# A change to a kernel

A Trainium2 kernel in raw Bass. Each change is traced through the code before it is run; then its result is given, and at the end why.

## The inputs

From the reference program:

~~~python
D_MODEL = 1024
BATCH = 1
SEQ = 256
DEPTH = 1
GRID_W = 64
N_DIFF_HEADS = 4
DIFF_HEAD_DIM = 64
DIFF_V_DIM = 2 * DIFF_HEAD_DIM
ROPE_THETA = 500000.0
ROPE_DIM = DIFF_HEAD_DIM // 4
Q_BLOCK = 128
N_NA_HEADS = 8
NA_HEAD_DIM = 64
NA_KR_MAX = 8
NA_KC = 16
A_QK_W = N_DIFF_HEADS * 2 * DIFF_HEAD_DIM
A_V_W = N_DIFF_HEADS * DIFF_V_DIM
B_W = N_NA_HEADS * NA_HEAD_DIM
IN_W = 2 * A_QK_W + A_V_W + 3 * B_W + 2 * D_MODEL
PEER_HEADS = 8
PEER_N_KEYS = 128
PEER_N_EXPERTS = PEER_N_KEYS * PEER_N_KEYS
PEER_QUERY_DIM = 256
PEER_TOPK = 16
PEER_TOKEN_BLOCK = 128
EPS = 1e-6
kernel_name = "hybrid_diffattn_natten_peer_block"
_drawn_inputs = setup_inputs
def setup_inputs(seed: int = 0) -> dict:
    key = jax.random.key(seed)
    ks = jax.random.split(key, 20)
    f32 = jnp.float32
    nrm = lambda k, shape, scale: jax.random.normal(k, shape, f32) * scale
    return {
        "x": nrm(ks[0], (BATCH, SEQ, D_MODEL), 1.0),
        "w_in": nrm(ks[1], (DEPTH, D_MODEL, IN_W), D_MODEL ** -0.5),
        "w_proj_a": nrm(ks[2], (DEPTH, A_V_W, D_MODEL), A_V_W ** -0.5),
        "w_proj_b": nrm(ks[3], (DEPTH, B_W, D_MODEL), B_W ** -0.5),
        "w_out": nrm(ks[4], (DEPTH, D_MODEL, D_MODEL), D_MODEL ** -0.5),
        "norm_mix": 1.0 + nrm(ks[5], (DEPTH, D_MODEL), 0.02),
        "norm_ffn": 1.0 + nrm(ks[6], (DEPTH, D_MODEL), 0.02),
        "norm_final": 1.0 + nrm(ks[7], (D_MODEL,), 0.02),
        "lambda_q1": nrm(ks[8], (DEPTH, DIFF_HEAD_DIM), 0.1),
        "lambda_k1": nrm(ks[9], (DEPTH, DIFF_HEAD_DIM), 0.1),
        "lambda_q2": nrm(ks[10], (DEPTH, DIFF_HEAD_DIM), 0.1),
        "lambda_k2": nrm(ks[11], (DEPTH, DIFF_HEAD_DIM), 0.1),
        "diff_subln": 1.0 + nrm(ks[12], (DEPTH, DIFF_V_DIM), 0.02),
        "na_rpb": nrm(ks[13], (DEPTH, N_NA_HEADS, 2 * NA_KR_MAX - 1, 2 * NA_KC - 1), 0.1),
        "peer_w_query": nrm(ks[14], (DEPTH, D_MODEL, PEER_HEADS * PEER_QUERY_DIM), D_MODEL ** -0.5),
        "peer_sub_keys": nrm(ks[15], (DEPTH, PEER_HEADS, 2, PEER_N_KEYS, PEER_QUERY_DIM // 2), (PEER_QUERY_DIM // 2) ** -0.5),
        "peer_u": nrm(ks[16], (DEPTH, PEER_N_EXPERTS, D_MODEL), D_MODEL ** -0.5),
        "peer_v": nrm(ks[17], (DEPTH, PEER_N_EXPERTS, D_MODEL), 0.5),
    }
def setup_inputs(seed=0):
    import zlib
    import numpy as np
    out = dict(_drawn_inputs(seed))
    spreads = {}
    factors = {'norm_final': 2.866, 'lambda_k1': 4.413, 'lambda_q2': 4.713}
    for name, (base, spread) in spreads.items():
        noise = np.random.default_rng([zlib.crc32(name.encode()), seed]).standard_normal(out[name].shape)
        drawn = base * np.exp(spread * noise) if base else spread * noise
        out[name] = __import__('jax').numpy.asarray(drawn.astype(out[name].dtype))
    for name, factor in factors.items():
        out[name] = (out[name] * factor).astype(out[name].dtype)
    return out
~~~

## The kernel

This version passes the check below. Parts that the changes do not touch are left out, as marked.

~~~python
from contextlib import ExitStack
import numpy as np
import concourse.bass as bass
from concourse import mybir
F32 = mybir.dt.float32
F32R = mybir.dt.float32r
U32 = mybir.dt.uint32
ALU = mybir.AluOpType
ACT = mybir.ActivationFunctionType
AX_X = mybir.AxisListType.X
P = 128
T = 256
TB = T // P
D = 1024
C = D // P
DH = 64
HA = 4
HB = 8
GRID_W, KC, KR_MAX = 64, 16, 8
ROWS = T // GRID_W
PH, NK, TOPK = 8, 128, 16
HP = PH * 2
EPS = 1e-6
LAM_INIT = 0.8 - 0.6 * float(np.exp(-0.0))
SCALE = DH ** -0.5
SINK = -3.0e38
MASKED = -1.0e30
T_QA, T_KA, T_VA = 0, HA, 2 * HA
T_QB = 3 * HA
T_KB, T_VB = T_QB + 4, T_QB + 8
T_GATE = T_QB + 12
T_PROJ = T_GATE + 16
T_OUT = T_PROJ + C
T_QUERY = T_OUT + C
T_U = T_QUERY + HP
NE_TILES = NK
T_V = T_U + NE_TILES
T_END = T_V + NE_TILES
RAW = 4
RING = 4
STORE_LAG = 5
LEAD = 3
UNROLL = 8
UNITS_A, UNITS_B = 8, 8
SLOT_A, SLOT_B = T_QB, T_GATE + 1
DVE_FRONT = ((RAW, T_QB), (T_GATE + 12, T_QUERY + 1))
ROTATE_AT = {2: 0, 3: 1, 4: 2, 5: 3, 6: 4, 7: 5, 9: 6, 11: 7}
RCOL_AT = 6
GTOK = 4
GSUB = 2
G_STEPS = T // GTOK
G_FIRST = 39
G_LAST = G_FIRST + (G_STEPS - 1) // 3 * 4 + (G_STEPS - 1) % 3
HOTS = 3
DVE_LO = 18
EXP_AT = 20
TURN_AT = 37
LO_LEAD = 2
SCAN_LAG = 6
TINY = 1.0e-30
SHORT_X, SHORT_Y = 4, 4
N_CAND = SHORT_X * TOPK + (TOPK - SHORT_X) * SHORT_Y
def g_step_at(i):
    at = i - G_FIRST
    if at < 0 or at % 4 == 3:
        return None
    k = at // 4 * 3 + at % 4
    return k if k < G_STEPS else None
CONST = {}
# ... lines 70 to 73 left out
N_CONST = _at
def unit_slot(n):
    return SLOT_A + n if n < UNITS_A else SLOT_B + n - UNITS_A
def units_at(slot, lag):
    return [n for n in range(UNITS_A + UNITS_B) if unit_slot(n) + lag == slot]
def token_pair(t):
    return T_VA <= t < T_QB or T_VB <= t < T_GATE
def bank_of(t):
    return (t // 2) % 2 if token_pair(t) else t % 2
def last_use(t):
    return max((x for x in range(t) if bank_of(x) == bank_of(t)), default=None)
def evac_engine(t):
    dve = lambda x: T_QB <= x < T_VB or T_GATE <= x < T_U
    same = [x for x in range(t + 1) if dve(x) == dve(t)]
    return dve(t), len(same)
def act_takings(t):
    return sum(not evac_engine(x)[0] for x in range(t))
def build(nc, stream, vrows, const, cols, keys, bias, lamv, gfin, h1_dram, a_dram, out):
    with ExitStack() as top:
        def psum(name, shape):
            return top.enter_context(nc.psum_tensor(name, shape, F32))
        def sem(name):
            return top.enter_context(nc.semaphore(name))
        def sbs(stack, name, shape, dt=F32):
            return stack.enter_context(nc.sbuf_tensor(name, shape, dt))
        raw = [sbs(top, f"raw{s}", [P, C, P]) for s in range(RAW)]
        whis = sbs(top, "whis", [P, RING, C, P], F32R)
        wlos = sbs(top, "wlos", [P, RING, C, P], F32R)
        whi = [whis[:, s] for s in range(RING)]
        wlo = [wlos[:, s] for s in range(RING)]
# ... lines 104 to 153 left out
        G = sbs(top, "G", [P, T, NK])
# ... lines 155 to 173 left out
        def K(name):
            a, b = CONST[name]
            return cst[:, a:b]
        ident = K("ident")
        pO = [psum("pO0", [P, 512]), psum("pO1", [P, 512])]
        pSS = psum("pSS", [P, 2, 512])
        pS = [pSS[:, 0, :], pSS[:, 1, :]]
# ... lines 181 to 183 left out
        pM = [psum("pM0", [P, 512]), psum("pM1", [P, 512])]
        acc = [pT, [pM[0][:], pM[1][:]]]
        raw_landed = [sem(f"raw_landed{s}") for s in range(RAW)]
        x_landed = [sem("x_landed0"), sem("x_landed1")]
        gains_landed = sem("gains_landed")
        const_landed = sem("const_landed")
        ones_ready = sem("ones_ready")
        squares_dve = sem("squares_dve")
        bias_landed = sem("bias_landed")
        keys_landed = sem("keys_landed")
        hi_ready = sem("hi_ready")
        lo_ready = sem("lo_ready")
        tile_done = sem("tile_done")
        evac_act = sem("evac_act")
        evac_dve = sem("evac_dve")
        dve_order = sem("dve_order")
        squares = sem("squares")
        ssq_done = sem("ssq_done")
        meansq = sem("meansq")
# ... lines 203 to 210 left out
        lam_sums = sem("lam_sums")
        lam_exps = sem("lam_exps")
        gain_hi = sem("gain_hi")
        gain_lo = sem("gain_lo")
        rot_done = sem("rot_done")
        roped = sem("roped")
        bias_masked = sem("bias_masked")
# ... lines 218 to 224 left out
        pv_done = sem("pv_done")
        pv_taken = sem("pv_taken")
# ... lines 227 to 234 left out
        m_hi = sem("m_hi")
        m_lo = sem("m_lo")
# ... lines 237 to 263 left out
        block = top.enter_context(nc.Block())
        @block.sync
        def _(sp):
            half = C // 2
            sp.dma_start(raw[0][:], stream[0]).then_inc(raw_landed[0], 16)
            sp.dma_start(col[:], cols).then_inc(gains_landed, 16)
            for q in range(2):
                sp.dma_start(xT[:, q * half:(q + 1) * half, :], const["xT"][:, q * half:(q + 1) * half, :]).then_inc(x_landed[q], 16)
            sp.dma_start(raw[1][:], stream[1]).then_inc(raw_landed[1], 16)
            sp.dma_start(rtmp[:, :, 0:2 * DH], lamv.to_broadcast([P, 2, 2 * DH])).then_inc(const_landed, 16)
            sp.dma_start(cst[:], const["cst"]).then_inc(const_landed, 16)
            for t in range(2, RAW):
                sp.dma_start(raw[t][:], stream[t]).then_inc(raw_landed[t], 16)
            sp.dma_start(iota, const["count"]).then_inc(const_landed, 16)
            def load(t, s, row):
                sp.wait_ge(lo_ready, t - RAW + 1)
                sp.dma_start(raw[s][:], row).then_inc(raw_landed[s], 16)
            for t in range(RAW, 2 * RAW):
                load(t, t % RAW, stream[t])
# ... lines 283 to 293 left out
            def store(i, s2):
                sp.wait_ge(evac_act, i + (act_takings(T_U) + 1))
                sp.dma_start(a_dram[i] if isinstance(i, int) else a_dram[bass.ds(i, 1)], ast[s2][:]).then_inc(a_stored[s2], 16)
# ... lines 297 to 309 left out
            def load_v(i, s):
                row = vrows[i] if isinstance(i, int) else vrows[bass.ds(i, 1)]
                sp.wait_ge(lo_ready, i + (T_V - RAW + 1))
                sp.dma_start(raw[s][:], row).then_inc(raw_landed[s], 16)
            def load_a(i, s):
                sp.wait_ge(w_ready, i - 3)
                sp.dma_start(aring[s][:], a_dram[bass.ds(i, 1)] if not isinstance(i, int) else a_dram[i]).then_inc(a_landed[s], 16)
# ... lines 317 to 339 left out
        def _(pool):
            pool.memset(ones[:], 1.0).then_inc(ones_ready, 1)
            def low(t, s):
                pool.wait_ge(hi_ready, t + 1)
                pool.tensor_tensor(wlo[s], raw[s][:], whi[s].bitcast(F32), ALU.subtract).then_inc(lo_ready, 1)
            pool.wait_ge(lo_ready, 1)
            for t in range(1, RAW):
                low(t, t % RING)
            pool.wait_ge(lo_ready, T_QB)
            for t in range(T_QB, T_GATE + 12):
                low(t, t % RING)
            pool.wait_ge(lo_ready, T_QUERY + 1)
            for t in range(T_QUERY + 1, T_U + DVE_LO):
                low(t, t % RING)
        @block.scalar
        def _(act):
            def hi(t, s, turn):
                act.wait_ge(raw_landed[s], turn * 16)
                if not (isinstance(t, int) and t < RING):
                    act.wait_ge(tile_done, t - RING + 1)
                act.activation(whi[s], raw[s][:], ACT.Copy).then_inc(hi_ready, 1)
            def landings(t):
                return t // RAW + 1
            def hi_at(t):
                if t < T_END:
                    hi(t, t % RING, landings(t))
            def gained_hi(gain0, c):
                act.activation((yhi if gain0 else xhi)[:, c, :], xT[:, c, :], ACT.Copy, scale=col[:, gain0 + c:gain0 + c + 1]).then_inc(gain_hi, 1)
            def rms_root(k):
                act.wait_ge(meansq, k)
                act.activation(rstd[:], rstd[:], ACT.Sqrt).then_inc(root, 1)
            def normed_hi(c):
                act.wait_ge(normed, c + 1)
                act.activation(xhi[:, c, :], gates[:, c, :], ACT.Copy).then_inc(norm_hi, 1)
            def tanh_gate(j):
                act.wait_ge(evac_dve, evac_engine(T_GATE + j)[1])
                act.activation(gates[:, j, :], gates[:, j, :], ACT.Tanh, scale=0.5).then_inc(gated, 1)
            act.preload_act_table(ACT.Sqrt)
            hi_at(0)
            act.wait_ge(gains_landed, 16)
            for c in range(C):
                act.wait_ge(x_landed[c // (C // 2)], 16)
                gained_hi(0, c)
            hi_at(1)
            act.activation(gates[:, 0:C // 2, :], xT[:, 0:C // 2, :], ACT.Square).then_inc(squares, 1)
            hi_at(2)
            hi_at(3)
            rms_root(1)
            act.wait_ge(lam_sums, 1)
            act.activation(lam[:, 2:4], lam[:, 0:2], ACT.Exp).then_inc(lam_exps, 1)
            for k in range(T_PROJ):
                if k:
                    hi_at(k + LEAD)
                if k < T_VA:
                    act.wait_ge(tile_done, k + 1)
                    act.activation(qkT[:, k, :], pO[k % 2][:, 0:T], ACT.Copy).then_inc(evac_act, 1)
                elif token_pair(k) and k % 2:
                    act.wait_ge(tile_done, k + 1)
                    if k == T_VA + 1:
                        act.wait_ge(rcol_ready, 1)
                    v = k - 1 - T_VA if k < T_QB else k - 1 - T_VB + HA
                    for b in range(TB):
                        last = act.activation(vtok[:, b, v:v + 2, :], pO[bank_of(k)][:, b * 2 * P:(b + 1) * 2 * P].rearrange("p (v n) -> p v n", v=2),
                                              ACT.Copy, scale=rcol[:, b:b + 1])
                    last.then_inc(evac_act, 2)
                if k > T_GATE:
                    tanh_gate(k - 1 - T_GATE)
                for n in units_at(k, 0):
                    act.wait_ge(max_ready, n + 1)
                    if n >= 2:
                        if n - 2 < UNITS_A:
# ... lines 411 to 438 left out
            def take_scores(hp):
                act.wait_ge(key_scores, hp + 1)
                act.activation(sc[:, :, hp, :], pS[hp % 2][:, 0:TB * NK].rearrange("p (b k) -> p b k", b=TB), ACT.Copy).then_inc(sbank_taken, 1)
# ... lines 442 to 450 left out
            def gelu(i):
                act.wait_ge(tile_done, T_U + i + 1)
                if i >= 2:
                    act.wait_ge(a_stored[i % 2], 16 * (i // 2))
                act.activation(ast[i % 2][:], pO[i % 2][:, 0:T], ACT.Gelu).then_inc(evac_act, 1)
            def low_hots(u):
                act.wait_ge(hots_ready, u + 1)
                last = None
                for tok in range(GSUB):
                    at = u * GSUB + tok
                    last = act.activation(ghot[:, u % HOTS, tok, 1, :], ghot[:, u % HOTS, tok, 0, :].bitcast(F32), ACT.Copy,
                                          scale=routeT[:, 2, at:at + 1])
                last.then_inc(low_hots_ready, 1)
# ... lines 464 to 482 left out
            def w_hi(i, s):
                act.wait_ge(w_ready, i + 1)
                if not (isinstance(i, int) and i < 2):
                    act.wait_ge(tile_done, i + (T_V - 1))
                act.activation(ghi[s % 2][:], wfull[s % 2][:], ACT.Copy).then_inc(ghi_ready, 1)
# ... lines 488 to 499 left out
            def half_sum(j):
                act.wait_ge(h2_ready, j + 1)
                if j >= 2:
                    act.wait_ge(fin_sum, j - 1)
                act.activation(fsq[:, (j % 2) * 512:(j % 2 + 1) * 512], htok[:, j // 2, (j % 2) * 512:(j % 2 + 1) * 512], ACT.Square,
                               accum_out=fin[:, j:j + 1]).then_inc(fin_sum, 1)
            def fin_rms(b):
                act.wait_ge(fin_ms, b + 1)
                act.activation(fin[:, 6 + b:7 + b], fin[:, 4 + b:5 + b], ACT.Sqrt, scale=1.0 / D).then_inc(fin_root, 1)
# ... lines 509 to 515 left out
        def _(dve):
            order = [0]
            def mark(ins):
                order[0] += 1
                ins.then_inc(dve_order, 1)
                return order[0]
            def link(ins):
                dve.wait_ge(dve_order, mark(ins))
            def low_w(t):
                dve.wait_ge(hi_ready, t + 1)
                dve.tensor_tensor(wlo[t % RING], raw[t % RING][:], whi[t % RING].bitcast(F32), ALU.subtract).then_inc(lo_ready, 1)
            def low_front(t):
                for first, stop in DVE_FRONT:
                    if first <= t < stop:
                        if t == first:
                            dve.wait_ge(lo_ready, first)
                        low_w(t)
            def gained_low(gain0, c):
                done = (C if gain0 else 0) + c + 1
                dve.wait_ge(gain_hi, done)
                hi, lo = (yhi, ylo) if gain0 else (xhi, xlo)
                dve.scalar_tensor_tensor(lo[:, c, :], xT[:, c, :], col[:, gain0 + c:gain0 + c + 1], hi[:, c, :].bitcast(F32),
                                         ALU.mult, ALU.subtract).then_inc(gain_lo, 1)
            def rms(k):
                dve.wait_ge(ssq_done, k)
                dve.tensor_scalar(rstd[:], pM[0][:, 0:T], 1.0 / D, EPS, ALU.mult, ALU.add).then_inc(meansq, 1)
                dve.wait_ge(root, k)
                dve.reciprocal(rstd[:], rstd[:]).then_inc(rstd_ready, 1)
                dve.wait_ge(rstd_ready, k)
            def normed_full(gain0, c):
                dve.scalar_tensor_tensor(gates[:, c, :], xT[:, c, :], col[:, gain0 + c:gain0 + c + 1], rstd[:],
                                         ALU.mult, ALU.mult).then_inc(normed, 1)
            def normed_low(c):
                dve.wait_ge(normed, c + 1)
                dve.wait_ge(norm_hi, c + 1)
                dve.tensor_tensor(xlo[:, c, :], gates[:, c, :], xhi[:, c, :].bitcast(F32), ALU.subtract).then_inc(norm_lo, 1)
            low_w(0)
            dve.wait_ge(gains_landed, 16)
            for c in range(C):
                dve.wait_ge(x_landed[c // (C // 2)], 16)
                gained_low(0, c)
            dve.tensor_tensor(gates[:, C // 2:C, :], xT[:, C // 2:C, :], xT[:, C // 2:C, :], ALU.mult).then_inc(squares_dve, 1)
            dve.wait_ge(const_landed, 16 * 3)
            for m in range(2):
                link(dve.tensor_tensor(mtmp[:, m, 0:DH], rtmp[:, m, 0:DH], rtmp[:, m, DH:2 * DH], ALU.mult))
            dve.tensor_reduce(lam[:, 0:2], mtmp[:, :, 0:DH], AX_X, ALU.add).then_inc(lam_sums, 1)
            rms(1)
            def lambda_rest():
                dve.wait_ge(lam_exps, 1)
                link(dve.tensor_tensor(lam[:, 4:5], lam[:, 3:4], lam[:, 2:3], ALU.subtract))
                link(dve.tensor_scalar(lam[:, 5:6], lam[:, 4:5], -LAM_INIT, None, ALU.add))
                link(dve.tensor_scalar(lam[:, 6:7], col[:, 2 * C:2 * C + 1], 1.0 - LAM_INIT, None, ALU.mult))
            def take_turned(n):
                if n >= 2:
                    dve.wait_ge(pv_done, n - 1)
                dve.wait_ge(probs_turned, n + 1)
                w = T if n < UNITS_A else 2 * T
                dve.tensor_copy(probT[:, n % 2, 0:w], pT[n % 2][:, 0:w]).then_inc(turned_taken, 1)
            def take_pv(n):
                dve.wait_ge(pv_done, n + 1)
                if n < UNITS_A:
                    h, b = n % HA, n // HA
                    dve.tensor_copy(oA[:, b, h, :], pM[n % 2][:, 0:P]).then_inc(pv_taken, 1)
                else:
                    h, b = (n - UNITS_A) % HA, (n - UNITS_A) // HA
                    dve.tensor_tensor(oB[:, b, h, :].rearrange("p (m v) -> p m v", m=2),
                                      pM[n % 2][:, 0:P].rearrange("p (m v) -> p m v", m=2),
                                      rz[:, n, :].unsqueeze(2).to_broadcast([P, 2, DH]), ALU.mult).then_inc(pv_taken, 1)
            def y_parts(j):
                half, b = j // 2, j % 2
                dve.wait_ge(y_turned, j + 1)
                if j:
                    dve.wait_ge(y_lo, j)
                src = pT[j % 2].rearrange("p (h t) -> p h t", h=HA)
                if half == 0:
                    dve.tensor_scalar(yf[:], src, lam[:, 6:7], None, ALU.mult).then_inc(y_full, 1)
                else:
                    dve.tensor_copy(yf[:], src).then_inc(y_full, 1)
                dve.wait_ge(y_full, j + 1)
                dve.wait_ge(y_hi, j + 1)
                at = (slice(None), slice(half * HA, (half + 1) * HA), slice(b * P, (b + 1) * P))
                dve.tensor_tensor(ylo[at], yf[:], yhi[at].bitcast(F32), ALU.subtract).then_inc(y_lo, 1)
            bview = biasm[:].rearrange("p b h (r c) -> p b (h r) c", c=GRID_W)
            tables = mfull
            def rope(r):
                if r % HA == 0:
                    scale = SCALE if r < HA else 1.0
                    dve.scalar_tensor_tensor(tables[:, 0, :], K("cos"), scale, rstd[:], ALU.mult, ALU.mult)
                    link(dve.scalar_tensor_tensor(tables[:, 1, :], K("sin"), scale, rstd[:], ALU.mult, ALU.mult))
                dve.wait_ge(evac_act, r + 1)
                dve.tensor_tensor(rtmp[:, 0, :], qkT[:, r, :], tables[:, 0, :], ALU.mult)
                dve.wait_ge(rot_done, r + 1)
                link(dve.tensor_tensor(rtmp[:, 1, :], pM[r % 2][:, 0:T], tables[:, 1, :], ALU.mult))
                dve.tensor_tensor(qkT[:, r, :], rtmp[:, 0, :], rtmp[:, 1, :], ALU.add).then_inc(roped, 1)
                dve.wait_ge(roped, r + 1)
            for k in range(T_PROJ + 1):
                if k == 0:
                    lambda_rest()
                if k < T_PROJ:
                    low_front(k + LEAD)
                if k in ROTATE_AT:
                    rope(ROTATE_AT[k])
                if k == RCOL_AT:
                    dve.wait_ge(rstd_turned, 1)
                    dve.tensor_copy(rcol[:], pTT[:, :, 0:1].rearrange("p b o -> p (b o)")).then_inc(rcol_ready, 1)
                if T_QB <= k < T_VB or T_GATE <= k < T_PROJ:
                    dve.wait_ge(tile_done, k + 1)
                    taken = qkT[:, k - T_QB + 8, :] if k < T_VB else gates[:, k - T_GATE, :]
                    dve.tensor_tensor(taken, pO[k % 2][:, 0:T], rstd[:], ALU.mult).then_inc(evac_dve, 1)
                for n in units_at(k, 1):
                    dve.wait_ge(exp_done, 2 * (n + 1))
                    if n < UNITS_A:
                        link(dve.reciprocal(rz[:, n, :], zs[:, n, :]))
                        link(dve.tensor_tensor(rz[:, n, 1:2], rz[:, n, 1:2], lam[:, 5:6], ALU.mult))
                        if n >= 2:
                            dve.wait_ge(probs_turned, n - 1)
                        link(dve.tensor_scalar(rtmp[:, 0, :], prob[:, n % 2, 1, :], rz[:, n, 1:2], None, ALU.mult))
                        dve.scalar_tensor_tensor(dif[:, n % 2, :], prob[:, n % 2, 0, :], rz[:, n, 0:1], rtmp[:, 0, :],
                                                 ALU.mult, ALU.add).then_inc(dif_ready, 1)
                        dve.wait_ge(dif_ready, n + 1)
                    else:
                        link(dve.reciprocal(rz[:, n, :], zs[:, n, :]))
                for n in units_at(k, 0):
# ... lines 639 to 641 left out
                    else:
# ... lines 643 to 647 left out
                        dve.scalar_tensor_tensor(prob[:, n % 2, :, :], pSS[:, :, 0:T], SCALE,
                                                 biasm[:, b, 2 * h:2 * h + 2, :], ALU.mult, ALU.add).then_inc(scores_taken, 1)
                        dve.wait_ge(scores_taken, n - UNITS_A + 1)
                        dve.tensor_reduce(nmx[:, n, :], prob[:, n % 2, :, :], AX_X, ALU.max, negate=True).then_inc(max_ready, 1)
                for n in units_at(k, 2):
                    take_turned(n)
                for n in units_at(k, 3):
                    take_pv(n)
                if T_VA <= k < T_VA + TB * ROWS:
                    part = k - T_VA
                    dve.wait_ge(bias_landed, 16)
                    view = bview[:, part // ROWS, (part % ROWS) * HB:(part % ROWS + 1) * HB, :]
                    dve.tensor_tensor(view, view, K("mask").unsqueeze(1).to_broadcast([P, HB, GRID_W]), ALU.add).then_inc(bias_masked, 1)
                if k == T_GATE - 1:
                    dve.wait_ge(pv_taken, UNITS_A)
                    flat = oA[:].rearrange("p b h v -> p (b h) v")
                    sq = gates[:, 0:4, :].rearrange("p a b -> p (a b)").rearrange("p (u v) -> p u v", v=P)
# ... lines 665 to 711 left out
            def best_keys(hp):
                dve.wait_ge(sbank_taken, hp + 1)
                return top16_both([top_v[:, b, hp, :] for b in range(TB)], [top_i[:, b, hp, :] for b in range(TB)],
                                  [sc[:, b, hp, :] for b in range(TB)], [scm[:, b, :] for b in range(TB)])
# ... lines 716 to 807 left out
            def add_low(k):
                dve.wait_ge(g_copied, k + 1)
                at = G[:, k * GTOK:(k + 1) * GTOK, :]
                dve.tensor_tensor(at, pG[k % 2][:].rearrange("p b (t h i) -> p (b t) h i", t=GSUB, h=2)[:, :, 1], at, ALU.add).then_inc(gbanks_free, 1)
            def weights(i, s, turn):
                dve.wait_ge(a_landed[s], turn * 16)
                mine = G[:, :, i:i + 1] if isinstance(i, int) else G[:, :, bass.ds(i, 1)]
                dve.tensor_tensor(wfull[s % 2][:], aring[s][:], mine.rearrange("p t o -> p (t o)"), ALU.mult).then_inc(w_ready, 1)
            def low(i, s):
                dve.wait_ge(w_ready, i + 1)
                dve.wait_ge(ghi_ready, i + 1)
                dve.tensor_tensor(glo[s % 2][:], wfull[s % 2][:], ghi[s % 2][:].bitcast(F32), ALU.subtract).then_inc(glo_ready, 1)
            def v_low(i, s):
                dve.wait_ge(hi_ready, i + (T_V + 1))
                dve.tensor_tensor(wlo[s], raw[s][:], whi[s].bitcast(F32), ALU.subtract).then_inc(lo_ready, 1)
            def next_parts(i, s, turn):
                dve.wait_ge(glo_ready, i + 1)
                if not isinstance(i, int) or i + 2 < NE_TILES:
                    weights(i + 2, (s + 2) % 4, turn)
                low(i + 1, s + 1)
                if not isinstance(i, int) or i + LEAD < NE_TILES:
                    v_low(i + LEAD, (s + LEAD) % RING)
# ... lines 830 to 857 left out
            def residual(j):
                b, q = j // 2, j % 2
                dve.wait_ge(acc_done, j + 1)
                part = htok[:, b, q * 512:(q + 1) * 512]
                dve.tensor_tensor(part, acc[b][q], part, ALU.add).then_inc(h2_ready, 1)
            def whole_sum(b):
                dve.wait_ge(fin_sum, 2 * b + 2)
                dve.scalar_tensor_tensor(fin[:, 4 + b:5 + b], fin[:, 2 * b:2 * b + 1], D * EPS, fin[:, 2 * b + 1:2 * b + 2],
                                         ALU.add, ALU.add).then_inc(fin_ms, 1)
            def inverse(b):
                dve.wait_ge(fin_root, b + 1)
                link(dve.reciprocal(fin[:, 8 + b:9 + b], fin[:, 6 + b:7 + b]))
            def rows_out(j):
                b, q = j // 2, j % 2
                dve.wait_ge(h2_ready, j + 1)
                part = htok[:, b, q * 512:(q + 1) * 512]
                dve.scalar_tensor_tensor(part, part, fin[:, 8 + b:9 + b], gf[:, q * 512:(q + 1) * 512], ALU.mult, ALU.mult).then_inc(out_ready, 1)
# ... lines 875 to 885 left out
            rows_out(3)
        @block.tensor
        def _(pe):
            def split_product(dst, terms, arriving=None):
                last = None
                for c, (sh, sl, mh, ml) in enumerate(terms):
                    if arriving is not None:
                        pe.wait_ge(arriving[0], arriving[1] + c + 1)
                    for q, (st, mv) in enumerate(((sh, mh), (sh, ml), (sl, mh))):
                        last = pe.matmul(dst, st, mv, start=(c == 0 and q == 0), stop=(c == len(terms) - 1 and q == 2))
                return last
            def tile_wait(t):
                pe.wait_ge(lo_ready, t + 1)
                if last_use(t) is not None:
                    by_dve, count = evac_engine(last_use(t))
                    pe.wait_ge(evac_dve if by_dve else evac_act, count)
            def tile(s, bank, mh, ml, arriving=None):
                return split_product(pO[bank][:, 0:T], [(whi[s][:, c, :], wlo[s][:, c, :], mh[:, c, :], ml[:, c, :]) for c in range(C)], arriving)
            def token_tiles(s, bank):
                last = None
                for b in range(TB):
                    tok = slice(b * P, (b + 1) * P)
                    last = split_product(pO[bank][:, b * 2 * P:(b + 1) * 2 * P],
                                         [(xhi[:, c, tok], xlo[:, c, tok], whis[:, s:s + 2, c, :], wlos[:, s:s + 2, c, :]) for c in range(C)])
                return last
            def square_sum(c, sem, count):
                pe.wait_ge(sem, count)
                ins = pe.matmul(pM[0][:, 0:T], ones[:], gates[:, c, :], start=c == 0, stop=c == C - 1)
                if c == C - 1:
                    ins.then_inc(ssq_done, 1)
            def rotate(k):
                pe.wait_ge(evac_act, k + 1)
                if k >= 2:
                    pe.wait_ge(roped, k - 1)
                pe.matmul(pM[k % 2][:, 0:T], K("rot"), qkT[:, k, :], start=True, stop=True).then_inc(rot_done, 1)
# ... lines 921 to 983 left out
                for h in range(HA):
                    last = pe.transpose(pT[j % 2][:, h * P:(h + 1) * P], src[:, b, h, :], ident)
                last.then_inc(y_turned, 1)
            for k in range(T_PROJ):
                if token_pair(k):
                    if k % 2 == 0:
                        tile_wait(k)
                    else:
                        pe.wait_ge(lo_ready, k + 1)
                        token_tiles(k % RING - 1, bank_of(k)).then_inc(tile_done, 2)
                else:
                    tile_wait(k)
                    tile(k % RING, bank_of(k), xhi, xlo, (gain_lo, 0) if k == 0 else None).then_inc(tile_done, 1)
                if k == 0:
                    pe.wait_ge(ones_ready, 1)
                    for c in range(C):
                        square_sum(c, squares if c < C // 2 else squares_dve, 1)
                    pe.wait_ge(const_landed, 16 * 3)
                if k in ROTATE_AT:
                    rotate(ROTATE_AT[k])
# ... lines 1004 to 1021 left out
            for k in range(T_PROJ, T_OUT):
                tile_wait(k)
                s = k % RING
                for half in range(2):
                    last = split_product(pO[k % 2][:, half * T:(half + 1) * T],
                                         [(whi[s][:, c, :], wlo[s][:, c, :], yhi[:, c, :], ylo[:, c, :]) for c in range(half * HA, (half + 1) * HA)])
                last.then_inc(tile_done, 1)
            for k in range(T_OUT, T_QUERY):
                tile_wait(k)
                tile(k % RING, k % 2, mhi, mlo, (m_lo, 0) if k == T_OUT else None).then_inc(tile_done, 1)
                if k >= T_OUT + 2:
                    square_sum(k - T_OUT - 2, squares, 1 + k - T_OUT - 1)
            square_sum(C - 2, squares, 1 + C - 1)
            def score_keys(hp):
                if hp == 0:
                    pe.wait_ge(keys_landed, 16)
                if hp >= 2:
                    pe.wait_ge(sbank_taken, hp - 1)
                pe.wait_ge(evac_dve, evac_engine(T_QUERY + hp)[1])
                last = None
                for b in range(TB):
                    last = pe.matmul(pS[hp % 2][:, b * NK:(b + 1) * NK], qp[:, hp, b * P:(b + 1) * P], keysT[:, hp, :], start=True, stop=True)
                last.then_inc(key_scores, 1)
            for k in range(T_QUERY, T_U):
                tile_wait(k)
                tile(k % RING, k % 2, yhi, ylo, (gain_lo, C) if k == T_QUERY else None).then_inc(tile_done, 1)
                j = k - T_QUERY
                if j == 0:
                    square_sum(C - 1, squares, 1 + C)
# ... lines 1051 to 1060 left out
            def g_tokens(k, p):
                u = k * 2 + p
                pe.wait_ge(hots_ready, u + 1)
                pe.wait_ge(low_hots_ready, u + 1)
                last = None
                for tok in range(GSUB):
                    last = pe.matmul(pG[k % 2][:, p, tok * 2 * P:(tok + 1) * 2 * P], hot1[:, u % HOTS, tok, :],
                                     ghot[:, u % HOTS, tok].rearrange("p h i -> p (h i)"), start=True, stop=True)
                last.then_inc(g_done, 1)
            def turn_route(b):
                last = None
                for a in range(3):
                    last = pe.transpose(pM[b][:, a * P:(a + 1) * P], route[:, b, a].rearrange("p h k -> p (h k)"), ident)
                last.then_inc(route_turned, 1)
# ... lines 1075 to 1123 left out
    def put(name, a):
        c[:, CONST[name][0]:CONST[name][1]] = a
# ... lines 1126 to 1128 left out
    half = rope // 2
# ... lines 1130 to 1148 left out
def kernel(x, w_in, w_proj_a, w_proj_b, w_out, norm_mix, norm_ffn, norm_final,
# ... lines 1150 to 1153 left out
    def tiles(w):
        w = np.asarray(w)
        return w.reshape(C, P, -1, P).transpose(2, 1, 0, 3)
    w_proj = np.concatenate([np.asarray(w_proj_a)[0], np.asarray(w_proj_b)[0]], axis=0)
    stream = np.concatenate([tiles(np.asarray(w_in)[0]), tiles(w_proj), tiles(np.asarray(w_out)[0]),
                             tiles(np.asarray(peer_w_query)[0]), tiles(np.asarray(peer_u)[0].T)], axis=0)
    vrows = np.asarray(peer_v)[0].reshape(NE_TILES, P, C, P)
    xT = np.asarray(x)[0].T.reshape(C, P, T).transpose(1, 0, 2)
    cols = np.concatenate([np.asarray(norm_mix)[0].reshape(C, P).T, np.asarray(norm_ffn)[0].reshape(C, P).T,
                           np.asarray(diff_subln)[0].reshape(P, 1)], axis=1)
    keys = np.asarray(peer_sub_keys)[0].reshape(HP, NK, P).transpose(2, 0, 1)
    tok = np.arange(T)
# ... lines 1166 to 1169 left out
    count = np.broadcast_to(np.arange(P, dtype=np.float32), (P, P))
    nc = bacc.Bacc("TRN2", target_bir_lowering=False, num_devices=1)
    arrays, aps = {}, {}
    for name, a in (("stream", stream), ("vrows", vrows), ("xTin", xT), ("consts", constants()), ("count", count), ("cols", cols),
# ... lines 1174 to 1176 left out
        aps[name] = nc.dram_tensor(f"in_{name}", a.shape, mybir.dt.from_np(a.dtype), kind="ExternalInput").ap()
    h1_dram = nc.dram_tensor("h1_scratch", (P, TB, D), F32).ap()
    a_dram = nc.dram_tensor("a_scratch", (NE_TILES, P, T), F32).ap()
    out = nc.dram_tensor("out_0", (P, TB, D), F32, kind="ExternalOutput").ap()
# ... lines 1181 to 1186 left out
~~~

## The check

Each version is built for the chip and then run in the instruction-level simulator with its race detector on. The run must end, and the outputs must be finite and agree with the reference within bounds. A version can fail by a data race, a semaphore race, a deadlock, NaN or inf, wrong values, a read of memory that it has not written, or a refusal by the build. The simulator fills memory that was never written with NaN and refuses most reads of bytes that still belong to an earlier tile. The race detector takes semaphore waits and drains, with what follows from them, as order. Queue order serves between TensorE's matmuls and transposes, except in the row-tile case below; on another engine it does not order a compute instruction's write after an earlier compute instruction's read, whatever the distance. It also counts as data races, when nothing orders them, two engines on one PSUM bank and 32-partition quadrant, reads included; two matmuls from different row tiles of one tiling mode into one bank and quadrant; and two Pool instructions in which different Q7 cores both read or both write the same 16 partitions, the cores being counted from each operand's start partition. A wait on an engine's compute instruction covers its earlier compute instructions. Most reads of SBUF or PSUM bytes last written under another tensor's name are refused, padding included.

## Change 1, to the kernel above

~~~diff
--- before.py
+++ after.py
@@ -43,8 +43,9 @@
 UNROLL = 8
 UNITS_A, UNITS_B = 8, 8
 SLOT_A, SLOT_B = T_QB, T_GATE + 1
-DVE_FRONT = ((RAW, T_QB), (T_GATE + 12, T_QUERY + 1))
-ROTATE_AT = {2: 0, 3: 1, 4: 2, 5: 3, 6: 4, 7: 5, 9: 6, 11: 7}
+DVE_FRONT = (1, T_QUERY + 1)
+ROTATE_AT = {r + 3: r for r in range(2 * HA)}
+WARM = 8
 RCOL_AT = 6
 GTOK = 4
 GSUB = 2
@@ -184,11 +185,12 @@
         pM = [psum("pM0", [P, 512]), psum("pM1", [P, 512])]
         acc = [pT, [pM[0][:], pM[1][:]]]
         raw_landed = [sem(f"raw_landed{s}") for s in range(RAW)]
-        x_landed = [sem("x_landed0"), sem("x_landed1")]
+        x_landed = [sem(f"x_landed{q}") for q in range(4)]
         gains_landed = sem("gains_landed")
         const_landed = sem("const_landed")
         ones_ready = sem("ones_ready")
         squares_dve = sem("squares_dve")
+        squares_added = sem("squares_added")
         bias_landed = sem("bias_landed")
         keys_landed = sem("keys_landed")
         hi_ready = sem("hi_ready")
@@ -264,16 +266,16 @@
         block = top.enter_context(nc.Block())
         @block.sync
         def _(sp):
-            half = C // 2
+            def load_x(q):
+                sp.dma_start(xT[:, 2 * q:2 * q + 2, :], const["xT"][:, 2 * q:2 * q + 2, :]).then_inc(x_landed[q], 16)
             sp.dma_start(raw[0][:], stream[0]).then_inc(raw_landed[0], 16)
-            sp.dma_start(col[:], cols).then_inc(gains_landed, 16)
-            for q in range(2):
-                sp.dma_start(xT[:, q * half:(q + 1) * half, :], const["xT"][:, q * half:(q + 1) * half, :]).then_inc(x_landed[q], 16)
-            sp.dma_start(raw[1][:], stream[1]).then_inc(raw_landed[1], 16)
+            load_x(1)
+            load_x(3)
+            for t in range(1, 3):
+                sp.dma_start(raw[t][:], stream[t]).then_inc(raw_landed[t], 16)
+            sp.dma_start(cst[:], const["cst"]).then_inc(const_landed, 16)
+            sp.dma_start(raw[3][:], stream[3]).then_inc(raw_landed[3], 16)
             sp.dma_start(rtmp[:, :, 0:2 * DH], lamv.to_broadcast([P, 2, 2 * DH])).then_inc(const_landed, 16)
-            sp.dma_start(cst[:], const["cst"]).then_inc(const_landed, 16)
-            for t in range(2, RAW):
-                sp.dma_start(raw[t][:], stream[t]).then_inc(raw_landed[t], 16)
             sp.dma_start(iota, const["count"]).then_inc(const_landed, 16)
             def load(t, s, row):
                 sp.wait_ge(lo_ready, t - RAW + 1)
@@ -342,12 +344,6 @@
             def low(t, s):
                 pool.wait_ge(hi_ready, t + 1)
                 pool.tensor_tensor(wlo[s], raw[s][:], whi[s].bitcast(F32), ALU.subtract).then_inc(lo_ready, 1)
-            pool.wait_ge(lo_ready, 1)
-            for t in range(1, RAW):
-                low(t, t % RING)
-            pool.wait_ge(lo_ready, T_QB)
-            for t in range(T_QB, T_GATE + 12):
-                low(t, t % RING)
             pool.wait_ge(lo_ready, T_QUERY + 1)
             for t in range(T_QUERY + 1, T_U + DVE_LO):
                 low(t, t % RING)
@@ -374,25 +370,30 @@
             def tanh_gate(j):
                 act.wait_ge(evac_dve, evac_engine(T_GATE + j)[1])
                 act.activation(gates[:, j, :], gates[:, j, :], ACT.Tanh, scale=0.5).then_inc(gated, 1)
+            act.dma_start(col[:], cols).then_inc(gains_landed, 16)
+            for q in (0, 2):
+                act.dma_start(xT[:, 2 * q:2 * q + 2, :], const["xT"][:, 2 * q:2 * q + 2, :]).then_inc(x_landed[q], 16)
             act.preload_act_table(ACT.Sqrt)
             hi_at(0)
             act.wait_ge(gains_landed, 16)
             for c in range(C):
-                act.wait_ge(x_landed[c // (C // 2)], 16)
+                act.wait_ge(x_landed[c // 2], 16)
                 gained_hi(0, c)
             hi_at(1)
+            hi_at(2)
             act.activation(gates[:, 0:C // 2, :], xT[:, 0:C // 2, :], ACT.Square).then_inc(squares, 1)
-            hi_at(2)
             hi_at(3)
-            rms_root(1)
-            act.wait_ge(lam_sums, 1)
-            act.activation(lam[:, 2:4], lam[:, 0:2], ACT.Exp).then_inc(lam_exps, 1)
             for k in range(T_PROJ):
                 if k:
                     hi_at(k + LEAD)
                 if k < T_VA:
                     act.wait_ge(tile_done, k + 1)
                     act.activation(qkT[:, k, :], pO[k % 2][:, 0:T], ACT.Copy).then_inc(evac_act, 1)
+                    if k == 2:
+                        rms_root(1)
+                    if k == 3:
+                        act.wait_ge(lam_sums, 1)
+                        act.activation(lam[:, 2:4], lam[:, 0:2], ACT.Exp).then_inc(lam_exps, 1)
                 elif token_pair(k) and k % 2:
                     act.wait_ge(tile_done, k + 1)
                     if k == T_VA + 1:
@@ -404,6 +405,10 @@
                     last.then_inc(evac_act, 2)
                 if k > T_GATE:
                     tanh_gate(k - 1 - T_GATE)
+                for n in units_at(k - 1, 3):
+                    if n < UNITS_A:
+                        act.wait_ge(pv_done, n + 1)
+                        act.activation(oA[:, n // HA, n % HA, :], pM[n % 2][:, 0:P], ACT.Copy).then_inc(pv_taken, 1)
                 for n in units_at(k, 0):
                     act.wait_ge(max_ready, n + 1)
                     if n >= 2:
@@ -525,11 +530,8 @@
                 dve.wait_ge(hi_ready, t + 1)
                 dve.tensor_tensor(wlo[t % RING], raw[t % RING][:], whi[t % RING].bitcast(F32), ALU.subtract).then_inc(lo_ready, 1)
             def low_front(t):
-                for first, stop in DVE_FRONT:
-                    if first <= t < stop:
-                        if t == first:
-                            dve.wait_ge(lo_ready, first)
-                        low_w(t)
+                if DVE_FRONT[0] <= t < DVE_FRONT[1]:
+                    low_w(t)
             def gained_low(gain0, c):
                 done = (C if gain0 else 0) + c + 1
                 dve.wait_ge(gain_hi, done)
@@ -538,7 +540,7 @@
                                          ALU.mult, ALU.subtract).then_inc(gain_lo, 1)
             def rms(k):
                 dve.wait_ge(ssq_done, k)
-                dve.tensor_scalar(rstd[:], pM[0][:, 0:T], 1.0 / D, EPS, ALU.mult, ALU.add).then_inc(meansq, 1)
+                dve.tensor_scalar(rstd[:], (pS[1] if k == 1 else pM[0])[:, 0:T], 1.0 / D, EPS, ALU.mult, ALU.add).then_inc(meansq, 1)
                 dve.wait_ge(root, k)
                 dve.reciprocal(rstd[:], rstd[:]).then_inc(rstd_ready, 1)
                 dve.wait_ge(rstd_ready, k)
@@ -552,14 +554,20 @@
             low_w(0)
             dve.wait_ge(gains_landed, 16)
             for c in range(C):
-                dve.wait_ge(x_landed[c // (C // 2)], 16)
+                dve.wait_ge(x_landed[c // 2], 16)
                 gained_low(0, c)
+            low_w(1)
+            low_w(2)
             dve.tensor_tensor(gates[:, C // 2:C, :], xT[:, C // 2:C, :], xT[:, C // 2:C, :], ALU.mult).then_inc(squares_dve, 1)
-            dve.wait_ge(const_landed, 16 * 3)
-            for m in range(2):
-                link(dve.tensor_tensor(mtmp[:, m, 0:DH], rtmp[:, m, 0:DH], rtmp[:, m, DH:2 * DH], ALU.mult))
-            dve.tensor_reduce(lam[:, 0:2], mtmp[:, :, 0:DH], AX_X, ALU.add).then_inc(lam_sums, 1)
-            rms(1)
+            dve.wait_ge(squares, 1)
+            dve.wait_ge(squares_dve, 1)
+            dve.tensor_tensor(gates[:, 0:C // 2, :], gates[:, 0:C // 2, :], gates[:, C // 2:C, :], ALU.add).then_inc(squares_added, 1)
+            low_w(3)
+            def lambda_sums():
+                dve.wait_ge(const_landed, 16 * 3)
+                for m in range(2):
+                    link(dve.tensor_tensor(mtmp[:, m, 0:DH], rtmp[:, m, 0:DH], rtmp[:, m, DH:2 * DH], ALU.mult))
+                dve.tensor_reduce(lam[:, 0:2], mtmp[:, :, 0:DH], AX_X, ALU.add).then_inc(lam_sums, 1)
             def lambda_rest():
                 dve.wait_ge(lam_exps, 1)
                 link(dve.tensor_tensor(lam[:, 4:5], lam[:, 3:4], lam[:, 2:3], ALU.subtract))
@@ -573,14 +581,10 @@
                 dve.tensor_copy(probT[:, n % 2, 0:w], pT[n % 2][:, 0:w]).then_inc(turned_taken, 1)
             def take_pv(n):
                 dve.wait_ge(pv_done, n + 1)
-                if n < UNITS_A:
-                    h, b = n % HA, n // HA
-                    dve.tensor_copy(oA[:, b, h, :], pM[n % 2][:, 0:P]).then_inc(pv_taken, 1)
-                else:
-                    h, b = (n - UNITS_A) % HA, (n - UNITS_A) // HA
-                    dve.tensor_tensor(oB[:, b, h, :].rearrange("p (m v) -> p m v", m=2),
-                                      pM[n % 2][:, 0:P].rearrange("p (m v) -> p m v", m=2),
-                                      rz[:, n, :].unsqueeze(2).to_broadcast([P, 2, DH]), ALU.mult).then_inc(pv_taken, 1)
+                h, b = (n - UNITS_A) % HA, (n - UNITS_A) // HA
+                dve.tensor_tensor(oB[:, b, h, :].rearrange("p (m v) -> p m v", m=2),
+                                  pM[n % 2][:, 0:P].rearrange("p (m v) -> p m v", m=2),
+                                  rz[:, n, :].unsqueeze(2).to_broadcast([P, 2, DH]), ALU.mult).then_inc(pv_taken, 1)
             def y_parts(j):
                 half, b = j // 2, j % 2
                 dve.wait_ge(y_turned, j + 1)
@@ -609,10 +613,14 @@
                 dve.tensor_tensor(qkT[:, r, :], rtmp[:, 0, :], rtmp[:, 1, :], ALU.add).then_inc(roped, 1)
                 dve.wait_ge(roped, r + 1)
             for k in range(T_PROJ + 1):
-                if k == 0:
+                if 0 < k < T_PROJ:
+                    low_front(k + LEAD)
+                if k == 1:
+                    lambda_sums()
+                if k == 2:
+                    rms(1)
+                if k == 5:
                     lambda_rest()
-                if k < T_PROJ:
-                    low_front(k + LEAD)
                 if k in ROTATE_AT:
                     rope(ROTATE_AT[k])
                 if k == RCOL_AT:
@@ -626,10 +634,9 @@
                     dve.wait_ge(exp_done, 2 * (n + 1))
                     if n < UNITS_A:
                         link(dve.reciprocal(rz[:, n, :], zs[:, n, :]))
-                        link(dve.tensor_tensor(rz[:, n, 1:2], rz[:, n, 1:2], lam[:, 5:6], ALU.mult))
                         if n >= 2:
                             dve.wait_ge(probs_turned, n - 1)
-                        link(dve.tensor_scalar(rtmp[:, 0, :], prob[:, n % 2, 1, :], rz[:, n, 1:2], None, ALU.mult))
+                        link(dve.tensor_scalar(rtmp[:, 0, :], prob[:, n % 2, 1, :], rz[:, n, 1:2], lam[:, 5:6], ALU.mult, ALU.mult))
                         dve.scalar_tensor_tensor(dif[:, n % 2, :], prob[:, n % 2, 0, :], rz[:, n, 0:1], rtmp[:, 0, :],
                                                  ALU.mult, ALU.add).then_inc(dif_ready, 1)
                         dve.wait_ge(dif_ready, n + 1)
@@ -652,12 +659,13 @@
                 for n in units_at(k, 2):
                     take_turned(n)
                 for n in units_at(k, 3):
-                    take_pv(n)
-                if T_VA <= k < T_VA + TB * ROWS:
-                    part = k - T_VA
+                    if n >= UNITS_A:
+                        take_pv(n)
+                if T_VA <= k < T_QB:
                     dve.wait_ge(bias_landed, 16)
-                    view = bview[:, part // ROWS, (part % ROWS) * HB:(part % ROWS + 1) * HB, :]
-                    dve.tensor_tensor(view, view, K("mask").unsqueeze(1).to_broadcast([P, HB, GRID_W]), ALU.add).then_inc(bias_masked, 1)
+                    for part in (2 * (k - T_VA), 2 * (k - T_VA) + 1):
+                        view = bview[:, part // ROWS, (part % ROWS) * HB:(part % ROWS + 1) * HB, :]
+                        dve.tensor_tensor(view, view, K("mask").unsqueeze(1).to_broadcast([P, HB, GRID_W]), ALU.add).then_inc(bias_masked, 1)
                 if k == T_GATE - 1:
                     dve.wait_ge(pv_taken, UNITS_A)
                     flat = oA[:].rearrange("p b h v -> p (b h) v")
@@ -886,11 +894,9 @@
             rows_out(3)
         @block.tensor
         def _(pe):
-            def split_product(dst, terms, arriving=None):
+            def split_product(dst, terms):
                 last = None
                 for c, (sh, sl, mh, ml) in enumerate(terms):
-                    if arriving is not None:
-                        pe.wait_ge(arriving[0], arriving[1] + c + 1)
                     for q, (st, mv) in enumerate(((sh, mh), (sh, ml), (sl, mh))):
                         last = pe.matmul(dst, st, mv, start=(c == 0 and q == 0), stop=(c == len(terms) - 1 and q == 2))
                 return last
@@ -899,15 +905,29 @@
                 if last_use(t) is not None:
                     by_dve, count = evac_engine(last_use(t))
                     pe.wait_ge(evac_dve if by_dve else evac_act, count)
-            def tile(s, bank, mh, ml, arriving=None):
-                return split_product(pO[bank][:, 0:T], [(whi[s][:, c, :], wlo[s][:, c, :], mh[:, c, :], ml[:, c, :]) for c in range(C)], arriving)
-            def token_tiles(s, bank):
+            def tile(s, bank, mh, ml):
+                return split_product(pO[bank][:, 0:T], [(whi[s][:, c, :], wlo[s][:, c, :], mh[:, c, :], ml[:, c, :]) for c in range(C)])
+            def tile_arriving(t, mh, ml, high, low):
+                if last_use(t) is not None:
+                    by_dve, count = evac_engine(last_use(t))
+                    pe.wait_ge(evac_dve if by_dve else evac_act, count)
+                s, dst = t % RING, pO[bank_of(t)][:, 0:T]
+                pe.wait_ge(hi_ready, t + 1)
+                for c in range(C):
+                    pe.wait_ge(high[0], high[1] + c + 1)
+                    pe.matmul(dst, whi[s][:, c, :], mh[:, c, :], start=c == 0, stop=False)
+                pe.wait_ge(lo_ready, t + 1)
+                for c in range(C):
+                    pe.matmul(dst, wlo[s][:, c, :], mh[:, c, :], start=False, stop=False)
                 last = None
-                for b in range(TB):
-                    tok = slice(b * P, (b + 1) * P)
-                    last = split_product(pO[bank][:, b * 2 * P:(b + 1) * 2 * P],
-                                         [(xhi[:, c, tok], xlo[:, c, tok], whis[:, s:s + 2, c, :], wlos[:, s:s + 2, c, :]) for c in range(C)])
+                for c in range(C):
+                    pe.wait_ge(low[0], low[1] + c + 1)
+                    last = pe.matmul(dst, whi[s][:, c, :], ml[:, c, :], start=False, stop=c == C - 1)
                 return last
+            def token_tiles(s, bank, b):
+                tok = slice(b * P, (b + 1) * P)
+                return split_product(pO[bank][:, b * 2 * P:(b + 1) * 2 * P],
+                                     [(xhi[:, c, tok], xlo[:, c, tok], whis[:, s:s + 2, c, :], wlos[:, s:s + 2, c, :]) for c in range(C)])
             def square_sum(c, sem, count):
                 pe.wait_ge(sem, count)
                 ins = pe.matmul(pM[0][:, 0:T], ones[:], gates[:, c, :], start=c == 0, stop=c == C - 1)
@@ -984,20 +1004,27 @@
                 for h in range(HA):
                     last = pe.transpose(pT[j % 2][:, h * P:(h + 1) * P], src[:, b, h, :], ident)
                 last.then_inc(y_turned, 1)
+            pe.wait_ge(ones_ready, 1)
+            for _ in range(WARM):
+                pe.matmul(pM[1][:, 0:P], ones[:], ones[:], start=True, stop=True)
             for k in range(T_PROJ):
-                if token_pair(k):
+                if k == 0:
+                    tile_arriving(0, xhi, xlo, (gain_hi, 0), (gain_lo, 0)).then_inc(tile_done, 1)
+                elif token_pair(k):
                     if k % 2 == 0:
                         tile_wait(k)
+                        pe.wait_ge(lo_ready, k + 2)
+                        token_tiles(k % RING, bank_of(k), 0)
                     else:
-                        pe.wait_ge(lo_ready, k + 1)
-                        token_tiles(k % RING - 1, bank_of(k)).then_inc(tile_done, 2)
+                        token_tiles(k % RING - 1, bank_of(k), 1).then_inc(tile_done, 2)
                 else:
                     tile_wait(k)
-                    tile(k % RING, bank_of(k), xhi, xlo, (gain_lo, 0) if k == 0 else None).then_inc(tile_done, 1)
-                if k == 0:
-                    pe.wait_ge(ones_ready, 1)
-                    for c in range(C):
-                        square_sum(c, squares if c < C // 2 else squares_dve, 1)
+                    tile(k % RING, bank_of(k), xhi, xlo).then_inc(tile_done, 1)
+                if k == 2:
+                    pe.wait_ge(squares_added, 1)
+                    for c in range(C // 2):
+                        last = pe.matmul(pS[1][:, 0:T], ones[:], gates[:, c, :], start=c == 0, stop=c == C // 2 - 1)
+                    last.then_inc(ssq_done, 1)
                     pe.wait_ge(const_landed, 16 * 3)
                 if k in ROTATE_AT:
                     rotate(ROTATE_AT[k])
@@ -1027,8 +1054,11 @@
                                          [(whi[s][:, c, :], wlo[s][:, c, :], yhi[:, c, :], ylo[:, c, :]) for c in range(half * HA, (half + 1) * HA)])
                 last.then_inc(tile_done, 1)
             for k in range(T_OUT, T_QUERY):
-                tile_wait(k)
-                tile(k % RING, k % 2, mhi, mlo, (m_lo, 0) if k == T_OUT else None).then_inc(tile_done, 1)
+                if k == T_OUT:
+                    tile_arriving(k, mhi, mlo, (m_hi, 0), (m_lo, 0)).then_inc(tile_done, 1)
+                else:
+                    tile_wait(k)
+                    tile(k % RING, k % 2, mhi, mlo).then_inc(tile_done, 1)
                 if k >= T_OUT + 2:
                     square_sum(k - T_OUT - 2, squares, 1 + k - T_OUT - 1)
             square_sum(C - 2, squares, 1 + C - 1)
@@ -1043,8 +1073,11 @@
                     last = pe.matmul(pS[hp % 2][:, b * NK:(b + 1) * NK], qp[:, hp, b * P:(b + 1) * P], keysT[:, hp, :], start=True, stop=True)
                 last.then_inc(key_scores, 1)
             for k in range(T_QUERY, T_U):
-                tile_wait(k)
-                tile(k % RING, k % 2, yhi, ylo, (gain_lo, C) if k == T_QUERY else None).then_inc(tile_done, 1)
+                if k == T_QUERY:
+                    tile_arriving(k, yhi, ylo, (gain_hi, C), (gain_lo, C)).then_inc(tile_done, 1)
+                else:
+                    tile_wait(k)
+                    tile(k % RING, k % 2, yhi, ylo).then_inc(tile_done, 1)
                 j = k - T_QUERY
                 if j == 0:
                     square_sum(C - 1, squares, 1 + C)
~~~

### Trace

1. The hunks, in order.
- Constants: one DVE range of low parts (1..T_QUERY), ROTATE_AT = {3:0 .. 10:7}, WARM = 8.
- Semaphores: four `x_landed`, new `squares_added`.
- Sync: loads reordered; half of xT and `col` move to the scalar queue.
- Pool: low parts for tiles 1..3 and 12..35 removed.
- Scalar: hi order, later `rms_root(1)` and Exp, and the evacuation of pM into oA for units 0..7.
- Vector: lows 1..3, squares added in place in `gates`, lambda and `rms(1)` inside the loop, rms from pS[1], a two-pointer `tensor_scalar`, `take_pv` only for units 8 up, two mask parts per slot.
- Tensor: `tile_arriving`, token pairs split over even and odd k, warm matmuls into pM[1], four-chunk square sum into pS[1].

2. Loads. `raw[0..3]` each get one increment of 16. `const_landed` still gets three (cst, rtmp, iota), so the wait for 48 means all three. xT chunks 2q, 2q+1 land on `x_landed[q]`; both readers wait on `x_landed[c // 2]`, so c=7 waits on q=3. `col` is awaited through `gains_landed` by both engines. The later Square reads xT[0:4] after waits on q=0,1. All bytes are covered.

3. Start-up order, deadlock question. Scalar: hi 0, eight gained_hi, hi 1, hi 2, Square, hi 3; none of these waits on Vector. Vector: low 0, gained_low, low 1 (hi_ready 2), low 2 (hi_ready 3), its own squares, `squares` 1, `squares_dve` 1, the add, low 3 (hi_ready 4). Every wait, those on the loads apart, is met by an earlier scalar instruction or Vector's own. The in-place add follows both writers of `gates`.

4. Square sum. Chunk c+4 is added to chunk c for c=0..3, then ones-matmuls over four chunks give the full sum over 1024. PE waits `squares_added` 1. Start is on c=0, stop on c=3, `ssq_done` on the last. `rms(1)` reads pS[1] after `ssq_done` 1. Can scores overwrite pS[1] before that read ends? rotate(2) at k=5 waits `roped` 1, and rope(0) follows rms(1) with its `rstd_ready` wait on Vector; units start at slot 12. The order stands.

5. First slots. Scalar k=0: evacuates tile 0. k=1: hi 4 waits tile_done 1. k=2: hi 5 (tile_done 2), evacuates tile 2, then waits `meansq` 1. Vector k=1: low 4, lambda_sums. k=2: low 5, then ssq_done 1, which PE gives after tile 2; tile 2 needs lo_ready 3 and evacuation of tile 0. Then `meansq`, `root`, reciprocal. PE tile 3 needs lo_ready 4 and evacuation of tile 1, both earlier. Exp at scalar k=3 waits on Vector k=1; `lambda_rest` at Vector k=5 waits on scalar k=3. No cycle. The slot where PE transposes rstd is left out; Vector uses it only at k=6.

6. rtmp and mtmp reuse. The lambda products read rtmp at k=1, each linked; rope first writes rtmp at k=3. `rstd_ready`, awaited on Vector itself, lies after the reduce, so the reads are finished.

7. Rotation. rotate(r) at PE k=r+3 waits evac_act r+1 and, from r=2, roped r-1, which Vector gives in slot r+1. rope(r) in slot r+3 waits rot_done r+1. For r=7, k=10: roped 6 comes from slot 8. pM[r%2] is not rewritten before its rope has ended.

8. Vector lows against PE. In slot k low(k+3) waits hi_ready k+4, and scalar's hi waits tile_done k. At k=9 that is 9, reached only as 10 once the pair 8,9 finishes; PE's second half in step 9 comes before rotate(6) and needs nothing of Vector slot 9. At k=21 tile_done 21 needs pair 20,21; PE step 20's later work needs Vector slot 20 at most. At k=8 PE waits lo_ready 10, given in slot 6; at k=22, lo_ready 24, given in slot 20. Each is earlier.

9. lo_ready producers. Tiles 0..56 are now all Vector. Pool first waits lo_ready T_QUERY+1 = 57, so Pool's increments follow every Vector one for these tiles. Does a removed Pool wait leave wlo unguarded? low_w waits hi_ready t+1, whose hi waited tile_done t-3, so slot t%4 has been read out.

10. Split token tiles. k=8: slots 0,1, bank 0, columns 0:256, after the evacuation of tile 6; k=9: columns 256:512. The second half's start clears the bank's bits on all four quadrants, but the first group is complete by then and its data stay, as the Trainium skill states for first_mm. Scalar reads after tile_done 10. Pairs 10 (bank 1, last use 7), 20 (bank 0, last use 18) and 22 (bank 1, last use 19) behave alike. Tile 12 waits for the evacuation of 9, count 10. There is no collision with the engine that reads the other bank.

11. `tile_arriving`. Tile 0: bank wait is none, hi_ready 1, gain_hi 1..8, lo_ready 1, gain_lo 1..8; the three products are accumulated with one start and one stop. T_QUERY uses gain_hi and gain_lo from 8; `gained_low` itself waits gain_hi at C + c + 1, which confirms the count. For T_OUT the increments of `m_hi` are in lines not printed; m_lo was counted per chunk, and the mode of m_hi cannot be read here.

12. pM to oA on scalar. Unit n is taken at k = slot+4: n=0 at 16, n=7 at 23, with b = n//4, h = n%4 as before. pv_done n+1 is produced by PE no later than the slot in which Vector formerly consumed it, slot+3. Vector's wait `pv_taken` 8 at slot 23 needs scalar's step 23: hi 26 waits tile_done 23, met by pair 22,23, whose PE steps need Vector slots no later than 22. So no cycle appears.

13. Is `pv_taken`, raised by two engines, a semaphore race? Scalar gives 1..8. Vector gives 9 upward from slot 28, after its own wait for 8 in slot 23. No wait at or below 8 can be met by Vector. oA is then read by Vector after that wait. PSUM reads by ScalarE are legal.

14. Two-pointer `tensor_scalar`. rz[:, n, 1:2] and lam[:, 5:6] are both fp32, so they share a dtype. The reciprocal is linked; lam[5] was linked in slot 5. rz of units below 8 has no other printed reader, and the product prob·rz·lam equals the former value. rtmp is guarded by the previous unit's `dif_ready` wait.

15. Mask parts: k=8..11 take parts 0..7, eight increments as before. Warm matmuls read `ones` after ones_ready and write pM[1], rewritten with start by rotate(1) on the same in-order engine. `half` and `arriving` have no remaining printed use in their scopes.

16. Weighing. The riskiest new access is scalar's pM-to-oA evacuation with its shared `pv_taken`; `dve.wait_ge(pv_taken, UNITS_A)` in slot T_GATE - 1 closes both the data order and the semaphore order. The residual risk lies in unprinted lines: the rstd transposition's slot and `m_hi`'s count. No fault follows from the printed lines, so a pass is forecast.

Verdict before the run: it passes the check (chance of passing: 82 in 100).

### Result

The version passed the check. It also gave the right result on a Trainium2 chip.

## Why change 1 passed

A near version failed with a data race:

~~~text
PsumBankConflict: PSUM bank conflict (core 0): PE WRITE(pM0) and the earlier DVE READ(pM0) both use PSUM bank 6, partitions 0-31, and nothing orders them: the earlier instruction is DVE instruction #20 and engine PE is only synchronized with DVE instructions through #14.
Prior Instruction I-2783 : DVE TensorScalarPtr wait:S[ssq_done]>=1 out=[dt.float32@rstd_set:[[256, 128], [1, 256]]] in=[dt.float32@pM0_set:[[512, 128], [1, 256]], 0.0009765625, 0.000001] op0=AluOpType.mult reverse0=False op1=AluOpType.add reverse1=False apply_transpose=False is_tensor_scalar_addr=False is_scalar_tensor_tensor=False is_tensor_tensor_scan=False negate_second_output=False  update:S[meansq]++1
[cut]
~~~

From that version to this one:

~~~diff
--- before.py
+++ after.py
@@ -541,5 +541,5 @@
             def rms(k):
                 dve.wait_ge(ssq_done, k)
-                dve.tensor_scalar(rstd[:], pM[0][:, 0:T], 1.0 / D, EPS, ALU.mult, ALU.add).then_inc(meansq, 1)
+                dve.tensor_scalar(rstd[:], (pS[1] if k == 1 else pM[0])[:, 0:T], 1.0 / D, EPS, ALU.mult, ALU.add).then_inc(meansq, 1)
                 dve.wait_ge(root, k)
                 dve.reciprocal(rstd[:], rstd[:]).then_inc(rstd_ready, 1)
@@ -1024,5 +1024,5 @@
                     pe.wait_ge(squares_added, 1)
                     for c in range(C // 2):
-                        last = pe.matmul(pM[0][:, 0:T], ones[:], gates[:, c, :], start=c == 0, stop=c == C // 2 - 1)
+                        last = pe.matmul(pS[1][:, 0:T], ones[:], gates[:, c, :], start=c == 0, stop=c == C // 2 - 1)
                     last.then_inc(ssq_done, 1)
                     pe.wait_ge(const_landed, 16 * 3)
~~~

The risk is where the mean-square sum sits when `rms(1)` reads it. The change moves `rms_root(1)` to after the evacuation of tile 2. Before, `rms_root(1)` preceded every evacuation, so `evac_act` 1, awaited in `rotate(0)`, implied `meansq` 1 and so the end of the Vector read of pM[0]. That protection is gone.

In the near version the sum stays in pM[0]. `rotate(0)` follows in slot 3 and writes pM[0]; it waits only `evac_act` 1, and `roped` only from k >= 2. Counting Vector instructions gives `low_w(3)` as #14 and the `rms(1)` read as #20. Tile 3 waits `lo_ready` 4, which is #14, exactly what the message reports for PE. The writer is therefore likely `rotate(0)`.

Here the sum goes to `pS[1]`. Units begin at slot 12, and long before that PE has waited `lo_ready` 7 for tile 6, given by Vector after `rms(1)`; `pe.wait_ge(roped, k - 1)` in `rotate(2)` also covers it. The lines that write the scores are not printed.

The rule comes from the message and the stated check: two engines on one bank and quadrant need an order. The Trainium skill's PSUM page says the hardware raises an error there.

The trace in hindsight. The forecast was right. Step 4 decided it: it orders the read of pS[1] before later writes through `roped` 1, although it does not say why pM[0] would have failed. Step 14 is false in "rz of units below 8 has no other printed reader": the following `scalar_tensor_tensor` reads `rz[:, n, 0:1]`. Only column 1 lost its factor, so the conclusion stands. Its "equals the former value" holds only up to rounding, since the three factors are now multiplied in another order. Steps 5, 11 and 12 leaned on unprinted lines: the rstd transposition, the increments of `m_hi`, and the PE side of `pv_done`. The passing run settles these for the check, and the correct result on the chip agrees.

To carry over. When a change moves a wait later on one engine, list the semaphores that had carried it to other engines, and check that the next TensorE write to each PSUM bank still follows the last read of that bank by another engine.
